# A change to a kernel

A Trainium2 kernel in Tile. Each change is traced through the code before it is run; then its result is given, and at the end why.

## The inputs

From the reference program:

~~~python
D_MODEL = 1024
BATCH = 1
SEQ = 2048
DEPTH = 2
N_A_LAYERS = DEPTH // 2
N_B_LAYERS = DEPTH - N_A_LAYERS
EPS = 1e-6
CHUNK = 128
A_WIDTH = 2 * D_MODEL
A_GROUP_WIDTH = 256
A_GROUPS = A_WIDTH // A_GROUP_WIDTH
HEAD_DIM = 128
DILATED_GROUPS = ((128, 1), (512, 4), (2048, 16))
N_GROUPS = len(DILATED_GROUPS)
Q_HEADS_PER_GROUP = D_MODEL // HEAD_DIM
KV_HEADS_PER_GROUP = 2
Q_PER_KV = Q_HEADS_PER_GROUP // KV_HEADS_PER_GROUP
N_Q_HEADS = N_GROUPS * Q_HEADS_PER_GROUP
N_KV_HEADS = N_GROUPS * KV_HEADS_PER_GROUP
B_WIDTH = Q_HEADS_PER_GROUP * HEAD_DIM
BAND = 128
kernel_name = "yoco_gmlp_dilated_hybrid"
_drawn_inputs = setup_inputs
def setup_inputs(seed: int = 0) -> dict:
    key = jax.random.key(seed)
    ks = jax.random.split(key, 24)
    nrm = lambda k, shape, sc: jax.random.normal(k, shape, jnp.float32) * sc
    D = D_MODEL
    return {
        "x": nrm(ks[0], (BATCH, SEQ, D), 1.0),
        "c": nrm(ks[1], (BATCH, D), 1.0),
        "a_ada_w": nrm(ks[2], (N_A_LAYERS, D, 3 * D), 0.5 * D ** -0.5),
        "a_ada_b": nrm(ks[3], (N_A_LAYERS, 3 * D), 0.01),
        "a_norm_g": 1.0 + nrm(ks[4], (N_A_LAYERS, D), 0.05),
        "a_w_in": nrm(ks[5], (N_A_LAYERS, D, 3 * A_WIDTH), D ** -0.5),
        "a_sgu_g": 1.0 + nrm(ks[6], (N_A_LAYERS, A_WIDTH), 0.05),
        "a_w_spatial": nrm(ks[7], (N_A_LAYERS, A_GROUPS, CHUNK, CHUNK), 0.5 * CHUNK ** -0.5),
        "a_b_spatial": 1.0 + nrm(ks[8], (N_A_LAYERS, A_GROUPS, CHUNK), 0.01),
        "a_w_out": nrm(ks[9], (N_A_LAYERS, A_WIDTH, D), A_WIDTH ** -0.5),
        "kv_ada_w": nrm(ks[10], (D, 2 * D), 0.5 * D ** -0.5),
        "kv_ada_b": nrm(ks[11], (2 * D,), 0.01),
        "kv_norm_g": 1.0 + nrm(ks[12], (D,), 0.05),
        "w_kv": nrm(ks[13], (D, 2 * N_KV_HEADS * HEAD_DIM), D ** -0.5),
        "k_norm_g": 1.0 + nrm(ks[14], (HEAD_DIM,), 0.05),
        "b_ada_w": nrm(ks[15], (N_B_LAYERS, D, 3 * D), 0.5 * D ** -0.5),
        "b_ada_b": nrm(ks[16], (N_B_LAYERS, 3 * D), 0.01),
        "b_norm_g": 1.0 + nrm(ks[17], (N_B_LAYERS, D), 0.05),
        "b_w_in": nrm(ks[18], (N_B_LAYERS, D, N_Q_HEADS * HEAD_DIM + B_WIDTH), D ** -0.5),
        "b_q_norm_g": 1.0 + nrm(ks[19], (N_B_LAYERS, HEAD_DIM), 0.05),
        "b_w_out": nrm(ks[20], (N_B_LAYERS, B_WIDTH, D), B_WIDTH ** -0.5),
    }
def setup_inputs(seed=0):
    import zlib
    import numpy as np
    out = dict(_drawn_inputs(seed))
    spreads = {}
    factors = {'a_ada_b': 8.0,
     'a_norm_g': 5.043,
     'a_sgu_g': 8.0,
     'a_b_spatial': 8.0,
     'kv_ada_b': 8.0,
     'kv_norm_g': 8.0,
     'k_norm_g': 8.0,
     'b_ada_b': 8.0,
     'b_norm_g': 8.0,
     'b_q_norm_g': 8.0}
    for name, (base, spread) in spreads.items():
        noise = np.random.default_rng([zlib.crc32(name.encode()), seed]).standard_normal(out[name].shape)
        drawn = base * np.exp(spread * noise) if base else spread * noise
        out[name] = __import__('jax').numpy.asarray(drawn.astype(out[name].dtype))
    for name, factor in factors.items():
        out[name] = (out[name] * factor).astype(out[name].dtype)
    return out
~~~

## The kernel

This version passes the check below. Parts that the changes do not touch are left out, as marked.

~~~python
from contextlib import ExitStack
import numpy as np
import concourse.bacc as bacc
import concourse.bass as bass
import concourse.tile as tile
from concourse import mybir
from concourse.bass_utils import run_bass_kernel_spmd
from concourse.masks import make_identity
from concourse._compat import with_exitstack
F32 = mybir.dt.float32
F32R = mybir.dt.float32r
AF = mybir.ActivationFunctionType
ALU = mybir.AluOpType
AX = mybir.AxisListType
P = 128
D = 1024
S = 2048
AW = 2048
NQ = 4
TPQ = 4
QT = TPQ * P
NT = S // P
KT = D // P
# ... lines 24 to 26 left out
BIG = 1.0e30
@with_exitstack
def trunk(ctx, tc, out, x, c, a_ada_w, a_ada_b, a_norm_g, a_w_in, a_sgu_g, a_w_spatial,
# ... lines 30 to 35 left out
    a_w_out = a_w_out[0]
# ... lines 37 to 40 left out
    wp = ctx.enter_context(tc.tile_pool(name="wp", bufs=8))
    rp = ctx.enter_context(tc.tile_pool(name="rp", bufs=5))
    ep = ctx.enter_context(tc.tile_pool(name="ep", bufs=6))
    bp = ctx.enter_context(tc.tile_pool(name="bp", bufs=2))
    sp = ctx.enter_context(tc.tile_pool(name="sp", bufs=4))
    tp = ctx.enter_context(tc.tile_pool(name="tp", bufs=8))
    ps = ctx.enter_context(tc.tile_pool(name="ps", bufs=4, space=bass.MemoryType.PSUM))
    dp = ctx.enter_context(tc.tile_pool(name="dp", bufs=1, space=bass.MemoryType.DRAM))
    cb = tc.alloc_tile_pool(name="cb", bufs=5)
    ap_ = None
    x1d = dp.tile([S, D], F32, name="x1d")
    kvd = dp.tile([S, 3, 512], F32, name="kvd")
    qd = [dp.tile([S, 2, 520], F32, name=f"qd{g}") for g in range(3)]
    od = [dp.tile([S, D], F32, name=f"od{g}") for g in range(3)]
    std = [dp.tile([S, 16], F32, name=f"std{g}") for g in range(3)]
    zd = dp.tile([S, D], F32, name="zd")
    gd = dp.tile([2, D], F32, name="gd")
# ... lines 58 to 63 stand in the diff
    fillers = []
    def fill(n):
        for _ in range(n):
            if not fillers:
                return
            g = fillers.pop(0)
            try:
                next(g)
                fillers.append(g)
            except StopIteration:
                pass
    rate = [0, 0]
    def tick(part=1.0):
        rate[1] += rate[0] * part
# ... lines 78 to 80 left out
    def drain():
        while fillers:
            fill(1)
    def evt(name, dt=F32):
        return ep.tile([P, 512], dt, tag="ev", name=name)
# ... lines 86 to 108 left out
        xt = cb.tile([P, D], F32, tag="xin", name=f"x_{t}")
# ... lines 110 to 130 left out
    nc.gpsimd.affine_select(dist, dist, pattern=[[-1, 256]], compare_op=ALU.is_ge,
                            fill=-BIG, base=P, channel_multiplier=1)
    nc.gpsimd.affine_select(dist, dist, pattern=[[1, 256]], compare_op=ALU.is_ge,
                            fill=-BIG, base=0, channel_multiplier=-1)
# ... lines 135 to 145 left out
                wt = cb.tile([P, 2, 512], F32, tag="xin", name=f"aw_{nm}{k}")
# ... lines 147 to 161 left out
        for _ in gen:
# ... lines 163 to 197 left out
        t = bp.tile([P, 512], F32, tag="bc", name=nm)
# ... lines 199 to 208 left out
    def wunits(w, k0, n0, nm, nk=KT, ordered=False):
        us = []
        for kk in range(nk):
            u = wp.tile([P, 2, 512], F32R, tag="w", name=f"w_{nm}{kk}")
            raw = rp.tile([P, 512], F32, tag="raw", name=f"raw_{nm}{kk}")
            ld = nc.sync.dma_start(raw, w[(k0 + kk) * P:(k0 + kk + 1) * P, n0:n0 + 512])
            last_ld[0] = ld
            if ordered:
                tc.keep_in_program_order(ld)
            split(u[:, 0, :], u[:, 1, :], raw)
            us.append(u)
        return us
    last_mm, last_ld = [None], [None]
    stores = []
    def store_late(n):
        for s in stores:
            s[0] += 1
        with tc.issue_after(last_ld[0].ins):
            while stores and stores[0][0] >= n:
                stores.pop(0)[1]()
    def mm3(pt, lh, ll, u, first, last, more=False):
        for a, w, f, e in ((lh, 0, first, False), (lh, 1, False, False), (ll, 0, False, last)):
            last_mm[0] = nc.tensor.matmul(pt, a, u[:, w, :], start=f, stop=e, skip_group_check=more)
    def whole(hh, hl):
        return lambda k: (hh[:, k, :], hl[:, k, :])
    def halves(ops, a, b):
        return lambda k: (ops[(a, b)[k // 4]][0][:, k % 4, :], ops[(a, b)[k // 4]][1][:, k % 4, :])
# ... lines 236 to 242 stand in the diff
            for pr in range(2):
                for t in (2 * pr, 2 * pr + 1):
                    if kh == 0:
                        pts[t] = pst(f"pd_{nm}_{t}", "d")
                for k in range(KT):
                    hi, lo = part(k)
                    for t in (2 * pr, 2 * pr + 1):
                        sl = slice(t * P, (t + 1) * P)
                        mm3(pts[t], hi[:, sl], lo[:, sl], us[k],
                            kh == 0 and k == 0, kh == len(hs) - 1 and k == KT - 1)
# ... lines 253 to 261 left out
    def combine_weights(blocks):
        todo = [(b, k) for b in blocks for k in range(4)]
        quads = {}
        def load(i):
            b, k = todo[i]
            w, n0 = block_of(b)
            q = quads[i] = []
            for r in range(2):
                t = cb.tile([P, 2, 512], F32, tag="xin", name=f"cw{b}{k}{r}")
                nc.sync.dma_start(t, w[(4 * r + k) * P:(4 * r + k + 1) * P, n0:n0 + D]
                                  .rearrange("p (c n) -> p c n", c=2))
                q += [t[:, c, :] for c in range(2)]
        def combine(i):
            t1, t3, t4, t2 = quads[i]
# ... lines 276 to 280 left out
        def store(i):
            b, k = todo[i]
            t1, t3, t4, t2 = quads.pop(i)
# ... lines 284 to 301 left out
    def presplit():
        us, raws = {}, {}
        for i in range(2 * KT + 2):
# ... lines 305 to 308 left out
                raws[i] = cb.tile([P, D], F32, tag="xin", name=f"rawo{n}{kk}")[:, 0:512]
                nc.sync.dma_start(raws[i], b_w_out[kk * P:(kk + 1) * P, n * 512:(n + 1) * 512])
            if 1 <= i <= 2 * KT:
                us[i - 1] = wp.tile([P, 2, 512], F32R, tag="w", name=f"wos{i - 1}")
# ... lines 313 to 315 left out
    def combine_out():
        for h in range(2):
            for k in range(4):
                q = []
                for r in range(2):
                    t = cb.tile([P, 2, 512], F32, tag="xin", name=f"co{h}{k}{r}")
                    nc.sync.dma_start(t, a_w_out[(8 * h + 4 * r + k) * P:(8 * h + 4 * r + k + 1) * P, :]
                                      .rearrange("p (c n) -> p c n", c=2))
                    q += [t[:, c, :] for c in range(2)]
                yield
                yield
                t1, t3, t4, t2 = q
                def keep(*todo):
                    us = []
                    for i, t in todo:
                        u = wp.tile([P, 2, 512], F32R, tag="w", name=f"cs{h}{k}{i}")
                        split(u[:, 0, :], u[:, 1, :], t)
                        us.append((i, u))
                    yield
                    for i, u in us:
                        nc.sync.dma_start(wtd[h, i, k], u.bitcast(F32))
                yield from keep((4, t1), (5, t4))
                yield from keep((6, t2))
                for o, a, b in ((t1, t3, t1), (t3, t2, t3), (t2, t2, t1), (t4, t4, t2)):
                    nc.gpsimd.tensor_tensor(o, a, b, ALU.subtract)
                yield
                yield
                yield from keep((0, t1), (1, t2))
                yield from keep((2, t3), (3, t4))
        made[0] = True
    def y_parts(mt):
        return [{"11": m[:, 0:4, 0:256], "12": m[:, 4:8, 0:256],
                 "21": m[:, 0:4, 256:512], "22": m[:, 4:8, 256:512]} for m in mt]
    def y_op(Q, n):
        return big.tile([P, 2, 2, 4, 256], F32R, tag="big", name=f"yo{Q}{n}")
    def y_sums(f):
# ... lines 352 to 368 stand in the diff
                if h:
                    store_late(0)
                todo = [(k, i) for k in range(4) for i in range(2)]
                if h in rows:
                    todo.sort(key=lambda ki: ki[1])
                for n, (k, i) in enumerate(todo):
                    sl = slice(i * P, (i + 1) * P)
                    mm3(pts[i], ops[a][:, h, 0, k, sl], ops[a][:, h, 1, k, sl], us[k],
                        first and h + k == 0, h == 1 and k == 3, True)
                    if n % 2 == 0:
                        continue
                    if at and at[0] == 4 * h + n // 2:
                        with tc.issue_after(last_mm[0].ins):
                            at[1]()
                    tick(0.2857)
            nxt.append(then())
# ... lines 385 to 388 left out
        def add(o, p, q):
            for i in range(2):
                nc.vector.tensor_tensor(o[i][:, 0:512], p[i], q[i][:, 0:512], ALU.add)
# ... lines 392 to 412 left out
        w = [rp.tile([P, 512], F32, tag="raw", name=f"ow{Q}{i}") for i in range(2)]
# ... lines 414 to 429 left out
    def sum_tile(nm):
        return tp.tile([P, 520], F32, tag="st", name=f"st_{nm}")
    def dense_s(ops, b, nm, evac):
# ... lines 433 to 436 left out
        w, n0 = block_of(b)
        src = {"11": (w, 0, n0), "21": (w, 4, n0), "22": (w, 4, n0 + 512)}
        src.update({f"t{i + 1}": (wt[b][i], 0, 0) for i in range(4)})
        def product(pts, a, w, first):
            us = wunits(*src[w], f"{nm}{w}_", 4)
            store_late(5)
            hh, hl = ops[a]
            for k in range(4):
                for i in range(2):
                    sl = slice(i * P, (i + 1) * P)
                    mm3(pts[i], hh[:, k, sl], hl[:, k, sl], us[k], first and k == 0, k == 3, True)
                tick(0.2857)
            job = jobs.pop(0) if jobs else None
            if job:
                with tc.issue_after(last_ld[0].ins):
                    job()
        def tmp(n):
            return [sum_tile(f"{nm}{n}{i}") for i in range(2)]
        def add(o, p, q):
            for i in range(2):
                nc.vector.tensor_tensor(o[i][:, 0:512], p[i], q[i][:, 0:512], ALU.add)
        product(x, "11", "11", True)
        u2 = tmp("u")
# ... lines 460 to 482 left out
    def dense_s2(ops, bs, nm, evac, late):
        x, y = ([pst(f"pd_{nm}{c}{i}", "d") for i in range(2)] for c in "ab")
        def weights(b, w):
            m_, n0 = block_of(b)
            src = {"11": (m_, 0, n0), "21": (m_, 4, n0), "22": (m_, 4, n0 + 512)}
            src.update({f"t{i + 1}": (wt[b][i], 0, 0) for i in range(4)})
            return wunits(*src[w], f"{nm}{b}{w}_", 4)
        def product(pts, a, b, w, first, us=None):
            us = us or weights(b, w)
            store_late(5)
            hh, hl = ops[a]
            for k in range(4):
                for i in range(2):
                    sl = slice(i * P, (i + 1) * P)
                    mm3(pts[i], hh[:, k, sl], hl[:, k, sl], us[k], first and k == 0, k == 3, True)
                tick(0.2857)
# ... lines 499 to 505 left out
        def add(o, p, q):
            for i in range(2):
                nc.vector.tensor_tensor(o[i][:, 0:512], p[i], q[i][:, 0:512], ALU.add)
        def put(b, r, src, n):
            for i in range(2):
                evac(b, i + r, src[i], n)
# ... lines 512 to 514 left out
        ready = weights(b0, "t4")
# ... lines 516 to 530 left out
        for b in bs:
# ... lines 532 to 538 left out
            product(x, "s3", b, "t3", True)
# ... lines 540 to 542 left out
            put(b, 2, w[b], 0)
            product(y, "s1", b, "t1", True)
            add(v, y, v)
            put(b, 2, v, 1)
            add(u[b], y, u[b])
            product(x, "s4", b, "22", True)
            add(u[b], x, u[b])
            put(b, 0, u[b], 1)
# ... lines 551 to 572 stand in the diff
                for w_, h_, s_, e_ in ((0, hi, first and k == 0, False), (0, lo, False, False),
                                       (1, hi, False, k == 3)):
# ... lines 575 to 601 stand in the diff
        src = {"11": (m_, 0, n0), "21": (m_, 4, n0), "22": (m_, 4, n0 + 512)}
        src.update({f"t{i + 1}": (wt[b][i], 0, 0) for i in range(4)})
        u = [sum_tile(f"{nm}u{i}")[:, 0:512] for i in range(4)]
# ... lines 605 to 607 left out
        def add(o, pt, p):
            nc.vector.tensor_tensor(o, pt, p, ALU.add)
        def c11(t, pt):
            put(t, 0, pt, evt(f"{nm}a{t}"), pt)
        def add_u(t, pt):
            add(u[t], pt, u[t])
        def add_w(t, pt):
            w.append(sum_tile(f"{nm}w{t}")[:, 0:512])
# ... lines 616 to 627 left out
        for a, q, first, take in (("11", "11", True, copy), ("12", "21", False, c11), ("s2", "t2", True, add_u),
                                  ("s1", "t1", True, add_w), ("s4", "22", False, c12),
                                  ("s3", "t3", True, c22), ("22", "t4", False, c21)):
            us = wunits(*src[q], f"{nm}{q}_", 4)
# ... lines 632 to 648 left out
    def make_h(H, half, aff, ops):
        Q = 2 * H + half
# ... lines 651 to 667 left out
        for pr in range(2):
            tok = slice(pr * 256, pr * 256 + 256)
            for k2 in range(0, KT, 2):
                pt = pst(f"pt_a{Q}{pr}{k2}").rearrange("p (k t) -> p k t", k=2)
                h = evt(f"h_a{Q}{pr}{k2}").rearrange("p (k t) -> p k t", k=2)
                for kk in range(2):
# ... lines 674 to 677 left out
                    nc.vector.tensor_scalar(h[:, kk, :], pt[:, kk, :], aff[0][:, k:k + 1], aff[1][:, k:k + 1],
                                            ALU.mult, ALU.add)
                nc.sync.dma_start(hd[H][half, :, k2:k2 + 2, tok], h)
                if ops:
                    hi, lo = (o[:, k2 % 4:k2 % 4 + 2, tok] for o in ops[k2 // 4])
                    nc.scalar.activation(hi, h, AF.Copy)
# ... lines 684 to 699 stand in the diff
                add(f["12"], f["12"], f["11"], ALU.add)
                keep("s4", k, f["12"])
                keep("s3", k, f["11"])
                if H:
                    keep("22", k, f["22"])
            else:
                add(f["21"], f["21"], f["22"], ALU.add)
                add(f["11"], f["21"], f["11"], ALU.subtract)
                keep("s2", k, f["11"])
                keep("s1", k, f["21"])
# ... lines 710 to 737 left out
    def make_ops(ops, keep, nm):
        def put(name, js, src):
            hi, lo = ops[name][0][:, js, :], ops[name][1][:, js, :]
            nc.scalar.activation(hi, src, AF.Copy)
            nc.vector.tensor_tensor(lo, src, hi.bitcast(F32), ALU.subtract)
        for j in (0, 2):
# ... lines 744 to 748 left out
            s1 = evt(f"s1_{nm}{j}").rearrange("p (k t) -> p k t", k=2)
# ... lines 750 to 777 left out
        nc.scalar.activation(junk, dst, AF.Square, accum_out=sqv[:, 8 * H + t, j:j + 1])
        stores.append([0, lambda: nc.sync.dma_start(vd[H][t * P:(t + 1) * P, j * 512:(j + 1) * 512], dst)])
    def begin(aff):
        w = a_ada_w[0].rearrange("(k p) (s n) -> p k s n", p=P, s=3)
        ops = {n: op_tile(f"a0{n}") for n in ("11", "12")}
# ... lines 783 to 796 left out
        def add(c, k):
            if k == 0:
                accs[c] = evt(f"acc_a{c}").rearrange("p (h n) -> p h n", h=2)
                return nc.vector.tensor_scalar(accs[c], aws[c][:, 0], sc[:, 0:1], None, ALU.mult)
            return nc.vector.scalar_tensor_tensor(accs[c], aws[c][:, k], sc[:, k:k + 1], accs[c],
                                                  ALU.mult, ALU.add)
# ... lines 803 to 842 left out
        def product(k, t):
            return nc.tensor.matmul(pts[t], hf[:, k, t * P:(t + 1) * P], ws[k // 2][:, k % 2, :],
                                    start=k == 0, stop=k == KT - 1)
# ... lines 846 to 864 left out
        last = scale(1)
        transposes(0, (0,))
        with tc.issue_after(last.ins):
            for k in range(KT):
                last = add(0, k)
        busy(30)
        squares(2)
        with tc.issue_after(last.ins):
            last = affine(0)
# ... lines 874 to 877 left out
        with tc.issue_after(last.ins):
# ... lines 879 to 881 left out
            last = scale(3)
        for c in range(4):
# ... lines 884 to 897 left out
            if more:
                with tc.issue_after(last.ins):
                    for k in range(0 if c else 2, KT):
                        last = add(c + 1, k)
            for i, (k, t) in enumerate(todo):
# ... lines 903 to 905 left out
                if i == (3 if c == 0 else 5) and more:
                    with tc.issue_after(mm.ins), tc.issue_after(last.ins):
                        last = affine(c + 1)
# ... lines 909 to 920 left out
    def plain_v(half, j, parts, ends=()):
        def ev(t, pt):
# ... lines 923 to 927 left out
    def layer_in(H, ops, ends):
        if H == 0:
# ... lines 930 to 934 left out
            drain()
# ... lines 936 to 939 left out
                    ops.update({n: op_tile(f"a0{n}") for n in ("s1", "s2")})
# ... lines 941 to 948 left out
        else:
            def sums(second, *names):
                ops.update({n: op_tile(f"a1{n}") for n in names})
                for _ in sums_h(1, ops, second):
                    pass
            while not {4, 5} <= combined:
                fill(1)
            for b in (4, 5):
                dense_v(1, b, ops, lambda t, n, src, dst, junk, b=b: v_put(1, t, 2 * (b - 4) + n, src, dst, junk),
                        {} if b == 5 else {"11": lambda: sums(False, "s2", "s1"),
                                           "21": lambda: sums(True, "s4", "s3", "22")})
        store_late(0)
        t8 = slice(8 * H, 8 * H + 8)
# ... lines 962 to 969 stand in the diff
            for half in range(2):
                v = wp.tile([P, 4, 256], F32, tag="w", name=f"vc{H}{g}{half}")
                nc.sync.dma_start(v, vd[H][half * QT:(half + 1) * QT, g * 256:(g + 1) * 256]
                                  .rearrange("(c p) e -> p c e", p=P))
                for c in range(4):
                    i = 8 * H + 4 * half + c
# ... lines 976 to 982 stand in the diff
                    nc.tensor.matmul(pm[:, c * P:(c + 1) * P], vch[half][:, c, i * P:(i + 1) * P],
                                     wst[:, g, :], start=True, stop=True)
                m = mt[i, half] = sum_tile(f"mt{H}_{e}{half}")[:, 0:512]
                nc.vector.scalar_tensor_tensor(
# ... lines 987 to 1012 stand in the diff
            while not made[0]:
                fill(1)
            for n, src in (("11", "11"), ("12", "12")):
                yo[n] = y_op(Q, n)
                for h in range(2):
                    split(yo[n][:, h, 0], yo[n][:, h, 1], fs[h][src])
            for f in fs:
                y_sums(f)
        else:
            for h in range(2):
                yh, yl = bigr(f"yh{Q}{h}"), bigr(f"yl{Q}{h}")
                for e in range(0, KT, 2):
                    split(yh[:, e:e + 2, :], yl[:, e:e + 2, :], mt[h][:, e:e + 2, :])
                yT.append(whole(yh, yl))
# ... lines 1027 to 1035 left out
        def done(t, n, tmp):
# ... lines 1037 to 1040 left out
            if seen[t] == 2:
# ... lines 1042 to 1050 left out
                if fast and t == 0:
                    xn = big.tile([P, TPQ, D], F32, tag="big", name=f"xn{Q}")
                    xs.extend(xn[:, i, :] for i in range(TPQ))
                nc.vector.tensor_scalar(xs[t] if fast else xts[t], xts[t], r[:, 0:1], None, ALU.mult)
        xs = []
        seen = [0] * TPQ
        ahead_kv = None
        first = lambda: norm_T2((xs or xts)[0:2], 0, hk, keep, f"b{Q}_1_")
        if fast:
            gbs = [bcast(gd[0:1, n * 512:(n + 1) * 512], f"ga{Q}{n}") for n in range(2)]
            def ev(t, n, a, b):
                tmp = evt(f"xo{Q}_{n}_{t}")
                if b is not None:
                    nc.vector.tensor_tensor(tmp, a, b, ALU.add)
# ... lines 1065 to 1071 stand in the diff
            gb = bcast(gd[0:1, n * 512:(n + 1) * 512], f"ga{Q}{n}")
            def ev(t, pt, n=n, gb=gb):
                tmp = evt(f"xo{Q}_{n}_{t}")
# ... lines 1075 to 1081 stand in the diff
        sq = sum_tile(f"hs_{nm}") if held else evt(f"hs_{nm}")
        nc.scalar.activation(sq[:, 0:w], pt[:, 0:w], AF.Square)
        s4 = sp.tile([P, 16], F32, tag="sq", name=f"s4_{nm}")
# ... lines 1085 to 1087 left out
        nc.vector.tensor_tensor(sq[:, 0:w].rearrange("p (h d) -> p h d", d=P),
                                pt[:, 0:w].rearrange("p (h d) -> p h d", d=P),
                                r[:, 0:nh].unsqueeze(2).broadcast_to([P, nh, P]), ALU.mult)
        return sq
    def wide_attention():
        for _ in range(6):
# ... lines 1094 to 1096 left out
        yield from attend([(2, b) for b in range(16)], lead=9, skew=2)
    def proj_B(Q, hk, hb, keep, rest, ahead, ready):
# ... lines 1099 to 1127 left out
        def q_block(g):
            def ev(t, src, n):
# ... lines 1130 to 1141 left out
                nc.gpsimd.tensor_tensor(src[:, 512:516], s4[:, 4:8],
                                        slopes[:, g * 8 + n * 4:g * 8 + n * 4 + 4], ALU.mult)
                stores.append([4 if Q == NQ - 1 and g == 2 else 0,
                               lambda: nc.sync.dma_start(qd[g][rows(t), n, :], src)])
            dense_s(hb, g, f"q{Q}{g}", ev)
        def z_block(_):
            def ev(t, src, n):
                held = Q == NQ - 1 and (t, n) not in ((0, 0), (1, 0))
                zt = src[:, 0:512] if held else evt(f"zb{n}{Q}_{t}")
                nc.scalar.activation(zt, src[:, 0:512], AF.Silu)
                put = lambda: nc.sync.dma_start(zd[rows(t), n * 512:(n + 1) * 512], zt)
                if Q == NQ - 1:
                    stores.append([-100 if held else 3, put])
                else:
# ... lines 1156 to 1162 stand in the diff
            pass
        if ops in fillers:
            fillers.remove(ops)
        while 2 not in combined:
            fill(1)
        q_block(2)
        if Q == NQ - 1:
            drain()
            kvr[0] = big.tile([P, 4, D], F32, tag="big", name="kvr")
            fillers.append(wide_attention())
            rate[0] = 9.2
        kv_block(0)
        if Q < NQ - 1:
# ... lines 1176 to 1214 left out
    def att_kv(g, b):
        prev, nk, _ = geom(g, b)
        if kvr[0] is None:
            kv = wp.tile([P, 2, 512], F32, tag="w", name=f"kv{g}_{b}")
        else:
            kv = ring(f"kv{g}_{b}").rearrange("p (b c) -> p b c", b=2)
# ... lines 1221 to 1229 left out
        g, b, kh = u["id"]
        _, nk, _ = geom(g, b)
# ... lines 1232 to 1235 left out
                    nc.tensor.transpose(pk[:, h, j, :], u["kv"][:, j, h, 0, :], ident)
# ... lines 1237 to 1257 left out
    def att_2(u):
        g, b, kh = u["id"]
        _, nk, hp = geom(g, b)
        w = nk * P
        u["pr"] = []
        for c in range(nk):
# ... lines 1264 to 1266 left out
            else:
                nm = f"pr{g}_{b}_{kh}{c}"
                pr = (sum_tile(nm)[:, 0:512].rearrange("p (h j) -> p h j", h=hp) if u["alt"] else
                      ap_.tile([P, hp, w], F32, tag="pr", name=nm))
# ... lines 1271 to 1299 left out
            if u["wrap"]:
# ... lines 1301 to 1305 left out
                nc.gpsimd.affine_select(prev, prev, pattern=[[0, hp], [1, P]], compare_op=ALU.is_gt,
                                        fill=0.0, base=0, channel_multiplier=-1)
                nc.gpsimd.tensor_tensor(own, own, prev, ALU.add)
    def att_3(u):
        g, b, kh = u["id"]
        _, nk, hp = geom(g, b)
# ... lines 1312 to 1340 left out
    def att_4(u):
        g, b, kh = u["id"]
        _, nk, hp = geom(g, b)
        if g == 0:
# ... lines 1345 to 1347 left out
            nc.vector.tensor_tensor(l1, l1, e1, ALU.mult)
            nc.vector.tensor_tensor(l0, l0, l1, ALU.add)
        po = pst(f"po{g}_{b}_{kh}")
        for h in range(4):
            for j in range(nk):
                nc.tensor.matmul(po[:, h * P:(h + 1) * P], u["pT"][h // hp][:, h % hp, j, :],
                                 u["kv"][:, j, kh, 1, :], start=j == 0, stop=j == nk - 1)
        ot = evt(f"ot{g}_{b}_{kh}")
        if g == 0:
            for h in range(4):
                hs = slice(h * P, (h + 1) * P)
                nc.vector.scalar_tensor_tensor(ot[:, hs], u["o1"][:, hs], stat[1][:, b, kh * 4 + h:kh * 4 + h + 1],
                                               po[:, hs], ALU.mult, ALU.add)
# ... lines 1361 to 1374 stand in the diff
              for g, b in blocks for kh in range(2)]
        def load(i):
            if i < len(us):
                g, b, kh = us[i]["id"]
                if kh == 0:
                    us[i]["kv"] = us[i + 1]["kv"] = att_kv(g, b)
                us[i]["qt"] = att_q(g, b, kh)
        def put():
            while outs:
                outs.pop(0)()
        load(0)
        for _ in range(lead):
            yield
        for i in range(len(us) + 2 + skew):
            for k, st in ((2 + skew, att_4), (1 + skew, att_3), (1, att_2), (0, att_1)):
                if k == 2 + skew:
                    put()
                if 0 <= i - k < len(us):
                    if k == 0:
                        load(i + 1)
                        if i % 2:
                            us[i]["kT"] = us[i - 1]["kT"]
                    st(us[i - k])
                    yield
                else:
                    yield
        put()
    sw = wst.rearrange("p (a g) (t c) -> p a (g t) c", a=4, c=16)
    def finish():
# ... lines 1404 to 1406 left out
        def weights(t0, t1):
            ts_ = slice(t0, t1)
            if t0 == 0:
                nc.sync.dma_start(std[2].rearrange("(i r) c -> i r c", r=16), stat[2])
                yield
                nc.sync.dma_start(st2, std[2].rearrange("(b i) c -> i b c", i=P))
                yield
                yield
            m_, d_ = mn[:, ts_], den[:, ts_]
            e_ = [st[:, ts_, 0:8] for st in (stat[0], st2)]
            l_ = [st[:, ts_, 8:16] for st in (stat[0], st2)]
            nc.vector.tensor_tensor(m_, e_[0], e_[1], ALU.min)
            for e in e_:
                nc.vector.tensor_tensor(e, m_, e, ALU.subtract)
            yield
            for e in e_:
                nc.scalar.activation(e, e, AF.Exp)
            yield
            for e, l in zip(e_, l_):
                nc.vector.tensor_tensor(l, l, e, ALU.mult)
            nc.vector.tensor_tensor(d_, l_[0], l_[1], ALU.add)
            nc.vector.reciprocal(d_, d_)
            for e in e_:
                nc.vector.tensor_tensor(e, e, d_, ALU.mult)
        def load(t):
            rw = slice(t * P, (t + 1) * P)
            tile_ = (lambda nm: wp.tile([P, D], F32, tag="w", name=nm)) if t else ring
            og = {}
            for g in (0, 2):
                og[g] = tile_(f"og{t}_{g}")
                nc.sync.dma_start(og[g], od[g][rw, :])
            if t == 1:
                og["z"] = [rp.tile([P, 512], F32, tag="raw", name=f"zt1_{n}") for n in range(2)]
                for n in range(2):
                    nc.sync.dma_start(og["z"][n], zd[rw, n * 512:(n + 1) * 512])
            else:
                og["z"] = tile_(f"zt{t}")
                nc.sync.dma_start(og["z"], zd[rw, :])
            return og
        def prepare(t, og):
# ... lines 1447 to 1450 left out
            for h in range(8):
                hs = slice(h * P, (h + 1) * P)
                nc.vector.scalar_tensor_tensor(y[:, hs], og[2][:, hs], st2[:, t, h:h + 1], y[:, hs],
                                               ALU.mult, ALU.add)
            if t == 1:
                for n in range(2):
                    ns = slice(n * 512, (n + 1) * 512)
                    nc.vector.tensor_tensor(y[:, ns], y[:, ns], og["z"][n], ALU.mult)
            else:
                nc.gpsimd.tensor_tensor(y, y, og["z"], ALU.mult)
# ... lines 1461 to 1473 stand in the diff
            yb = ybs[t] = big.tile([P, 2, KT, P], F32R, tag="big", name=f"yb{t}")
            for q in range(2):
                py = pst(f"pyb{t}_{q}").rearrange("p (k t) -> p k t", k=4)
# ... lines 1477 to 1480 left out
                nc.vector.tensor_tensor(yb[:, 1, ks, :], py, yb[:, 0, ks, :].bitcast(F32), ALU.subtract)
        fs = first()
        fillers.append(fs)
# ... lines 1484 to 1493 stand in the diff
        ys[1] = prepare(1, ogs[1])
        ogs.update({t: load(t) for t in (2, 3)})
        store_late(-200)
        for t in range(NT):
            rw = slice(t * P, (t + 1) * P)
            yb = ybs[t]
            for n in range(2):
                ns = slice(n * 512, (n + 1) * 512)
                xr = rp.tile([P, 512], F32, tag="raw", name=f"xr1{t}_{n}")
                nc.sync.dma_start(xr, x1d[rw, ns])
                pt = pst(f"pf{t}_{n}", "d")
                if n and t + 1 < NT:
                    make_yb(t + 1)
                    if t + 2 < NT:
                        ys[t + 2] = prepare(t + 2, ogs[t + 2])
# ... lines 1509 to 1514 stand in the diff
                    w_ = wo[n, k // 4][:, k % 4]
                    nc.tensor.matmul(pt, yb[:, 0, k, :], w_[:, 0, :], start=k == 0, stop=False)
                    nc.tensor.matmul(pt, yb[:, 0, k, :], w_[:, 1, :], start=False, stop=False)
                    nc.tensor.matmul(pt, yb[:, 1, k, :], w_[:, 0, :], start=False, stop=k == KT - 1)
                    tick(0.125)
                while ends_:
                    ends_.pop(0)()
                o_ = rp.tile([P, 512], F32, tag="raw", name=f"of{t}_{n}")
                nc.vector.tensor_tensor(o_, pt, gb[n], ALU.mult)
                nc.gpsimd.tensor_tensor(o_, o_, xr, ALU.add)
                ends_.append(lambda rw=rw, ns=ns, o_=o_: nc.sync.dma_start(out[rw, ns], o_))
        while ends_:
            ends_.pop(0)()
    affa, affk, affb = (tuple(cp.tile([P, KT], F32, name=f"aff{n}{i}") for i in range(2))
                        for n in "akb")
    def rest_of_ada():
        yield from ada_gate(a_ada_w[0], a_ada_b, 0, "ga")
        yield from ada_affine(affk, kv_ada_w, late["kb"], late["kg"], "k")
        yield from ada_affine(affb, b_ada_w[0], late["bb"], late["bg"], "b")
# ... lines 1534 to 1546 stand in the diff
    ops, ends = begin(affa)
    late_constants()
    spatial_weights()
    mt = None
    for Q in range(NQ):
        H = Q // 2
        if Q % 2 == 0:
# ... lines 1554 to 1568 stand in the diff
                fillers.append(next_h())
                rate[0] = 1.7
            else:
                drain()
                nxt["fin"] = finish()
                next(nxt["fin"])
# ... lines 1575 to 1582 stand in the diff
_INS = ("x", "c", "a_ada_w", "a_ada_b", "a_norm_g", "a_w_in", "a_sgu_g", "a_w_spatial",
        "a_b_spatial", "a_w_out", "kv_ada_w", "kv_ada_b", "kv_norm_g", "w_kv", "k_norm_g",
        "b_ada_w", "b_ada_b", "b_norm_g", "b_w_in", "b_q_norm_g", "b_w_out")
_OUTS = (((1, S, D), np.float32),)
def kernel(**inputs):
    arrays = {f"in_{n}_dram": np.asarray(inputs[n]) for n in _INS}
    w = np.asarray(inputs["a_w_in"])[0].reshape(2, 4, P, 3, 8, 2, P)[:, :, :, (0, 2)]
    w_uz = np.ascontiguousarray(w.transpose(3, 4, 0, 5, 2, 1, 6)).reshape(2, 8, 4, P, 4, P)
    arrays["in_w_uz_dram"] = w_uz
    nc = bacc.Bacc("TRN2", target_bir_lowering=False, num_devices=1, dynamic_dma_scratch_size=256)
    ins = [nc.dram_tensor(f"in_{n}_dram", np.asarray(inputs[n]).shape,
                          mybir.dt.from_np(np.asarray(inputs[n]).dtype),
                          kind="ExternalInput").ap() for n in _INS]
    ins.append(nc.dram_tensor("in_w_uz_dram", w_uz.shape, mybir.dt.from_np(w_uz.dtype),
                              kind="ExternalInput").ap())
    outs = [nc.dram_tensor(f"out_{i}_dram", shape, mybir.dt.from_np(np.dtype(dt)),
                           kind="ExternalOutput").ap() for i, (shape, dt) in enumerate(_OUTS)]
# ... lines 1600 to 1603 left out
~~~

## The check

Each version is built for the chip and then run in the instruction-level simulator with its race detector on. The run must end, and the outputs must be finite and agree with the reference within bounds. A version can fail by a data race, a semaphore race, a deadlock, NaN or inf, wrong values, a read of memory that it has not written, or a refusal by the build. The simulator fills memory that was never written with NaN and refuses most reads of bytes that still belong to an earlier tile. Tile gives a tile its slot at its first write; tiles of one tag take their slots in the order in which the code first writes them, while other ready work may be reordered; a deadlock over slots is found when the kernel is built.

## Change 1, to the kernel above

~~~diff
--- before.py
+++ after.py
@@ -58,6 +58,7 @@
     wod = dp.tile([2, KT, P, 2, 512], F32, name="wod")
     hd = [dp.tile([2, P, KT, QT], F32, name=f"hd{h}") for h in range(2)]
     vd = [dp.tile([2 * QT, AW], F32, name=f"vd{h}") for h in range(2)]
+    cd = dp.tile([2, KT, 4, P, 512], F32, name="cd")
     yd = [dp.tile([P, 2 * KT, QT], F32, name=f"yd{q}") for q in range(NQ)]
     wtd = dp.tile([2, 7, 4, P, 2, 512], F32, name="wtd")
     wt = [[dp.tile([512, 512], F32, name=f"wt{b}_{i}") for i in range(4)] for b in range(6)]
@@ -236,7 +237,7 @@
     def dense(hs, w, n0, nm, evac, early=None, ready=None):
         pts = {}
         for kh, part in enumerate(hs):
-            us = wunits(w, kh * KT, n0, f"{nm}_{kh}_") if ready is None else ready
+            us = wunits(w, kh * KT, n0, f"{nm}_{kh}_") if ready is None or kh else ready
             if len(us) < KT:
                 us = us + wunits(w, len(us), n0, f"{nm}_{kh}b_", KT - len(us))
             store_late(0)
@@ -352,17 +353,19 @@
         nc.vector.tensor_tensor(f["21"], f["21"], f["22"], ALU.add)
         nc.vector.tensor_tensor(f["11"], f["21"], f["11"], ALU.subtract)
         nc.vector.tensor_tensor(f["12"], f["12"], f["11"], ALU.subtract)
-    def dense_o(Q, ops, fs, evac, hook, after):
+    place = {"t1": 0, "t2": 1, "t3": 2, "t4": 3, "11": 4, "21": 5, "22": 6}
+    def o_weights(Q, w, h):
+        us = []
+        for k in range(4):
+            u = wp.tile([P, 2, 512], F32R, tag="w", name=f"w_o{Q}{w}{h}_{k}")
+            last_ld[0] = nc.sync.dma_start(u.bitcast(F32), wtd[h, place[w], k])
+            us.append(u)
+        return us
+    def dense_o(Q, ops, fs, evac, hook, after, begun):
         x, y = ([pst(f"pd_o{Q}{c}{i}", "d") for i in range(2)] for c in "ab")
-        place = {"t1": 0, "t2": 1, "t3": 2, "t4": 3, "11": 4, "21": 5, "22": 6}
         def weights(w, h):
-            us = []
-            for k in range(4):
-                u = wp.tile([P, 2, 512], F32R, tag="w", name=f"w_o{Q}{w}{h}_{k}")
-                last_ld[0] = nc.sync.dma_start(u.bitcast(F32), wtd[h, place[w], k])
-                us.append(u)
-            return us
-        nxt = []
+            return o_weights(Q, w, h)
+        nxt = [begun] if begun else []
         def product(pts, a, w, first, then, at=None, rows=()):
             for h in range(2):
                 us = nxt.pop() if nxt else weights(w, h)
@@ -551,22 +554,36 @@
             x, y = y, x
     def gate_block(H, g, kind, ops, put):
         nm = f"{'uz'[kind]}{H}{g}"
+        order = ("11", "t2", "t1", "21", "t3", "22", "t4")
         raw = {}
-        for i in (0, 1, 3, 2):
-            n = ("11", "12", "21", "22")[i]
-            raw[n] = rp.tile([P, 4, P], F32, tag="raw", name=f"raw_{nm}{n}")
-            last_ld[0] = nc.sync.dma_start(raw[n], w_uz[kind, g, i])
-        raw["t1"], raw["t2"] = (bp.tile([P, 4, P], F32, tag="bc", name=f"{nm}t{i}") for i in "12")
-        nc.gpsimd.tensor_tensor(raw["t1"], raw["12"], raw["11"], ALU.subtract)
-        nc.gpsimd.tensor_tensor(raw["t2"], raw["22"], raw["t1"], ALU.subtract)
-        raw["t3"] = raw["12"]
-        nc.gpsimd.tensor_tensor(raw["t3"], raw["22"], raw["12"], ALU.subtract)
+        def load(n, pool, tag, src):
+            raw[n] = pool.tile([P, 4, P], F32, tag=tag, name=f"raw_{nm}{n}")
+            last_ld[0] = nc.sync.dma_start(raw[n], src.rearrange("p (k c) -> p k c", k=4) if len(src.shape) == 2 else src)
+        if H == 0:
+            for i in (0, 1, 3, 2):
+                pool, tag = (rp, "raw") if i in (0, 2) else (ep, "ev")
+                load(("11", "12", "21", "22")[i], pool, tag, w_uz[kind, g, i])
+            raw["t1"], raw["t2"] = (bp.tile([P, 4, P], F32, tag="bc", name=f"{nm}t{i}") for i in "12")
+            def less(o, a, b):
+                nc.vector.tensor_tensor(raw[o], raw[a], raw[b], ALU.subtract)
+                i = int(o[1]) - 1
+                stores.append([0, lambda t=raw[o]: nc.sync.dma_start(
+                    cd[kind, g, i].rearrange("p (k c) -> p k c", k=4), t)])
+            less("t1", "12", "11")
+            less("t2", "22", "t1")
+            raw["t3"] = raw["12"]
+            less("t3", "22", "12")
+        else:
+            for j, n in enumerate(order):
+                pool, tag = (bp, "bc") if j in (3, 6) else (rp, "raw")
+                src = cd[kind, g, int(n[1]) - 1] if n[0] == "t" else w_uz[kind, g, 2 * int(n[0]) + int(n[1]) - 3]
+                load(n, pool, tag, src)
         def product(pt, a, w, first):
             u = wp.tile([P, 2, 4, P], F32R, tag="w", name=f"w_{nm}{w}")
             split(u[:, 0], u[:, 1], raw[w])
-            if w == "21":
+            if w == "21" and H == 0:
                 raw["t4"] = raw["21"]
-                nc.gpsimd.tensor_tensor(raw["t4"], raw["21"], raw["t2"], ALU.subtract)
+                less("t4", "21", "t2")
             store_late(1)
             hi, lo = ops[a]
             for k in range(4):
@@ -575,27 +592,27 @@
                     last_mm[0] = nc.tensor.matmul(pt, u[:, w_, k, :], h_[:, k, :], start=s_, stop=e_,
                                                   skip_group_check=True)
                 tick(0.25)
+        def add(o, a, b):
+            nc.vector.tensor_tensor(o, a, b, ALU.add)
         x, y, s, t = (pst(f"pd_{nm}{i}", "d") for i in "xyst")
         product(x, "11", "11", True)
-        u2 = sum_tile(f"{nm}u")[:, 0:512]
+        u2, w = (sum_tile(f"{nm}{i}")[:, 0:512] for i in "uw")
         nc.scalar.activation(u2, x, AF.Copy)
         product(y, "s2", "t2", True)
-        nc.vector.tensor_tensor(u2, y, u2, ALU.add)
+        add(u2, y, u2)
+        product(s, "s1", "t1", True)
+        add(w, s, u2)
         product(x, "12", "21", False)
-        put(0, 0, x, None)
-        product(s, "s1", "t1", True)
-        w = sum_tile(f"{nm}w")[:, 0:512]
-        nc.vector.tensor_tensor(w, s, u2, ALU.add)
+        put(0, 0, x)
         product(t, "s3", "t3", True)
-        nc.vector.tensor_tensor(w, t, w, ALU.add)
-        put(1, 1, w, w)
+        add(y, t, w)
+        put(1, 1, y)
         product(s, "s4", "22", False)
-        c = evt(f"{nm}c")
-        nc.vector.tensor_tensor(c, s, u2, ALU.add)
-        put(1, 0, c, c)
+        add(s, s, u2)
+        put(1, 0, s)
         product(t, "22", "t4", False)
-        nc.vector.tensor_tensor(u2, t, u2, ALU.add)
-        put(0, 1, u2, u2)
+        add(t, t, u2)
+        put(0, 1, t)
     def dense_v(H, b, ops, put, after):
         nm = f"v{H}{b}"
         m_, n0 = block_of(b)
@@ -684,16 +701,23 @@
                     nc.gpsimd.tensor_tensor(lo, h, hi.bitcast(F32), ALU.subtract)
                 yield
     def sums_h(H, ops, second):
-        def load(n, k):
-            t = sum_tile(f"f{H}{second}{n}{k}")[:, 0:QT]
-            half, c = int(n[0]) - 1, int(n[1]) - 1
-            nc.sync.dma_start(t, hd[H][half, :, 4 * c + k, :])
-            return t
+        def load(ns, k):
+            if H:
+                t = cb.tile([P, 2, QT], F32, tag="xin", name=f"f{H}{second}{ns}{k}")
+                ts = [t[:, i, :] for i in range(2)]
+            else:
+                ts = [sum_tile(f"f{H}{second}{n}{k}")[:, 0:QT] for n in ns]
+            for n, t in zip(ns, ts):
+                half, c = int(n[0]) - 1, int(n[1]) - 1
+                nc.sync.dma_start(t, hd[H][half, :, 4 * c + k, :])
+                f[n] = t
         def keep(n, k, src):
             split(ops[n][0][:, k, :], ops[n][1][:, k, :], src)
         add = lambda o, a, b, op: nc.vector.tensor_tensor(o, a, b, op)
         for k in range(4):
-            f = {n: load(n, k) for n in (("11", "21", "12", "22") if second else ("21", "22", "11"))}
+            f = {}
+            for ns in (("11", "21"), ("12", "22")) if second else (("21", "22"), ("11",)):
+                load(ns, k)
             if second:
                 add(f["11"], f["11"], f["21"], ALU.subtract)
                 add(f["12"], f["12"], f["22"], ALU.subtract)
@@ -962,8 +986,11 @@
         nc.vector.tensor_reduce(rvs[:, t8], sqv[:, t8, :], AX.X, ALU.add)
         nc.gpsimd.tensor_scalar(rvs[:, t8], rvs[:, t8], 1.0 / AW, EPS, ALU.mult, ALU.add)
         nc.gpsimd.tensor_tensor(rvs[:, t8], rvs[:, t8], mhalf[:, 0:8], ALU.pow)
-        rate[0] = 1.25 if H == 0 else 1.65
+        rate[0] = 0.65 if H == 0 else 1.7
         if H:
+            nonlocal ap_
+            cb.release()
+            ap_ = ctx.enter_context(tc.tile_pool(name="ap", bufs=2, reuse_waits="tile"))
             fillers.append(locals_of((0, 1)))
         for g in range(8):
             vch = []
@@ -976,7 +1003,7 @@
                     nc.scalar.activation(v[:, c, :], v[:, c, :], AF.Copy, scale=rvs[:, i:i + 1])
                 vch.append(v)
             mt = {}
-            def put_u(i, half, src, dst):
+            def put_u(i, half, src):
                 e = 2 * g + i
                 pm = pst(f"pm{H}_{e}{half}")
                 for c in range(4):
@@ -987,26 +1014,40 @@
                     m.rearrange("p (c t) -> p c t", t=P), pm.rearrange("p (c t) -> p c t", t=P),
                     late["sgu"][:, e:e + 1], late["b_s"][:, g, :].unsqueeze(1).broadcast_to([P, TPQ, P]),
                     ALU.mult, ALU.add)
-                dst = evt(f"u{H}_{e}{half}") if dst is None else dst
-                nc.scalar.activation(dst, src, AF.Gelu_apprx_tanh)
-                nc.vector.tensor_tensor(m, m, dst, ALU.mult)
-            def put_z(i, half, src, dst):
+                nc.scalar.activation(src, src, AF.Gelu_apprx_tanh)
+                nc.vector.tensor_tensor(m, src, m, ALU.mult)
+            def put_z(i, half, src):
                 m = mt[i, half]
-                dst = evt(f"z{H}_{2 * g + i}{half}") if dst is None else dst
-                nc.scalar.activation(dst, src, AF.Silu)
-                nc.vector.tensor_tensor(m, m, dst, ALU.mult)
+                nc.scalar.activation(src, src, AF.Silu)
+                nc.vector.tensor_tensor(m, src, m, ALU.mult)
                 stores.append([0, lambda e=2 * g + i: nc.sync.dma_start(yd[2 * H + half][:, e, :], m)])
             gate_block(H, g, 0, ops, put_u)
             gate_block(H, g, 1, ops, put_z)
         store_late(0)
     def load_y(Q):
         mt = [big.tile([P, KT, QT], F32, tag="big", name=f"y{Q}{h}") for h in range(2)]
-        for h in range(2):
-            for a, b in ((0, 4), (4, 6), (6, 8)):
-                nc.sync.dma_start(mt[h][:, a:b, :], yd[Q][:, 8 * h + a:8 * h + b, :])
-        return mt
+        def part(h, a, b):
+            nc.sync.dma_start(mt[h][:, a:b, :], yd[Q][:, 8 * h + a:8 * h + b, :])
+        return mt, part
     def layer_out(Q, mt):
         yT, yo = [], {}
+        begun = None
+        if Q % 2 == 0:
+            mt, part = mt
+            if Q == 0:
+                part(0, 0, 4)
+                part(0, 4, 8)
+                begun = wunits(a_w_out, 0, 0, f"o{Q}0_0_")
+                part(1, 0, 4)
+                part(1, 4, 6)
+                part(1, 6, 8)
+            else:
+                part(0, 0, 4)
+                part(1, 0, 4)
+                begun = o_weights(Q, "11", 0)
+                part(0, 4, 8)
+                part(1, 4, 6)
+                part(1, 6, 8)
         fast = Q >= 1
         fs = y_parts(mt)
         if fast:
@@ -1065,7 +1106,7 @@
                 nc.vector.tensor_tensor(tmp, a if b is None else tmp, gbs[n], ALU.mult)
                 done(t, n, tmp)
             ahead_kv = dense_o(Q, yo, fs, ev, (6, lambda: (operands(), first())),
-                               lambda: wunits(w_kv, 0, 1024, f"kv{Q}2_0_", 4))
+                               lambda: wunits(w_kv, 0, 1024, f"kv{Q}2_0_", 4), begun)
         else:
             operands()
         for n in range(0 if fast else 2):
@@ -1075,7 +1116,7 @@
                 nc.vector.tensor_tensor(tmp, pt, gb, ALU.mult)
                 done(t, n, tmp)
             dense(yT, a_w_out, n * 512, f"o{Q}{n}", ev,
-                  {(1, 2): first} if n else None)
+                  {(1, 2): first} if n else None, None if n else begun)
         return hk, hb, keep, lambda: (norm_T2((xs or xts)[2:4], 1, hk, keep, f"b{Q}_3_"), store_late(0)), ahead_kv
     def head_norm_store(pt, nh, nm, held=False):
         w = nh * P
@@ -1156,7 +1197,7 @@
                     put()
             dense_s(hb, 3, f"z{Q}b", ev)
         ops = make_ops(hb, keep, f"b{Q}")
-        rate[0] = 1.7 if Q < 3 else 5.0
+        rate[0] = 1.7 if Q < 3 else 3.4
         kv_block(2, {(0, 2): lambda: (rest(), fillers.insert(0, ops))}, ready)
         kv_block(1)
         for _ in ops:
@@ -1361,14 +1402,15 @@
         else:
             evac_copy(ot, po)
         outs.append(lambda: nc.sync.dma_start(blk_rows(od[g], g, b)[:, kh * 512:(kh + 1) * 512], ot))
-    def attend_local(Q, wrap=False, alt=False):
+    def attend_local(Q, wrap=False, alt=False, both=True):
         bs = range(4 * Q, 4 * Q + 4)
         yield from attend([(1, b) for b in bs], wrap, int(alt), 1 + (wrap or alt), wrap or alt)
         v = stat[1][:, 4 * Q:4 * Q + 4, :]
         nc.sync.dma_start(std[1].rearrange("(n i r) c -> i n r c", n=4, r=4)[:, Q], v)
         yield
         nc.sync.dma_start(v, std[1].rearrange("(b i) c -> i b c", i=P)[:, 4 * Q:4 * Q + 4])
-        yield from attend([(0, b) for b in bs], wrap, 3, 1 + (wrap or alt), wrap or alt)
+        if both:
+            yield from near(Q, wrap, alt)
     outs = []
     def attend(blocks, wrap=False, lead=0, skew=1, alt=False):
         us = [{"id": (g, b, kh), "wrap": wrap and geom(g, b)[1] == 2, "alt": alt and kh == 1}
@@ -1461,13 +1503,16 @@
             return y
         ogs, ys, ybs, ends_ = {}, {}, {}, []
         def first():
-            yield from weights(0, NT - TPQ)
+            yield from weights(0, NT - 2 * TPQ)
             ogs[0] = load(0)
             yield
             yield
             yield
             ys[0] = prepare(0, ogs[0])
-        def last():
+        def last(reached):
+            yield from near(NQ - 2, False, True)
+            yield from weights(NT - 2 * TPQ, NT - TPQ)
+            reached.append(1)
             yield from attend_local(NQ - 1, False, True)
             yield from weights(NT - TPQ, NT)
         def make_yb(t):
@@ -1484,10 +1529,11 @@
         rate[0] = 2.0
         yield
         drain()
-        local = last()
+        reached = []
+        local = last(reached)
         next(local)
         fillers.append(local)
-        rate[0] = 5.0
+        rate[0] = 8.0
         ogs[1] = load(1)
         with tc.issue_after(last_mm[0].ins):
             make_yb(0)
@@ -1509,6 +1555,8 @@
                     if t + 3 == NT - TPQ:
                         drain()
                         ogs[t + 3] = load(t + 3)
+                    while t + 4 == NT - 2 * TPQ and not reached:
+                        fill(1)
                     if t + 4 < NT and t + 4 != NT - TPQ:
                         ogs[t + 4] = load(t + 4)
                 for k in range(KT):
@@ -1534,13 +1582,15 @@
     def side_work():
         yield from delayed(rest_of_ada())
         yield from combine_weights((2, 1, 0, 3))
-        yield from combine_out()
         yield from delayed(ada_gate(b_ada_w[0], b_ada_b, 1, "gb"))
+    def more_side_work():
         yield from combine_weights((4, 5))
         yield from presplit()
     def locals_of(qs):
         for q in qs:
             yield from attend_local(q, True)
+    def near(Q, wrap, alt):
+        yield from attend([(0, b) for b in range(4 * Q, 4 * Q + 4)], wrap, 3, 1 + (wrap or alt), wrap or alt)
     def next_h():
         yield from make_h(1, 0, affa, (ops["11"], ops["12"]))
         yield from make_h(1, 1, affa, None)
@@ -1554,15 +1604,23 @@
             layer_in(H, ops, ends)
             mt = load_y(Q)
         if Q == 3:
-            fillers.append(locals_of((2,)))
-        rate[0] = (1.6, 1.6, 1.0, 3.1)[Q]
+            fillers.append(attend_local(2, True, False, False))
+        if Q == 0:
+            drain()
+            fillers.append(combine_out())
+        if Q == 1:
+            fillers.append(more_side_work())
+        rate[0] = (3.0, 1.0, 1.5, 2.3)[Q]
         hk, hb, keep, rest, ahead_kv = layer_out(Q, mt)
         if Q == 2:
             drain()
         nxt = {}
         def ahead(Q=Q):
             if Q % 2 == 0:
-                nxt["y"] = load_y(Q + 1)
+                nxt["y"], part = load_y(Q + 1)
+                for h in range(2):
+                    for a in (0, 4):
+                        part(h, a, a + 4)
             elif Q == 1:
                 ops.clear()
                 ops.update({n: op_tile(f"a1{n}") for n in ("11", "12")})
@@ -1575,8 +1633,6 @@
         proj_B(Q, hk, hb, keep, rest, ahead, ahead_kv)
         if Q == 1:
             drain()
-            cb.release()
-            ap_ = ctx.enter_context(tc.tile_pool(name="ap", bufs=2, reuse_waits="tile"))
         mt = nxt.get("y")
     for _ in nxt["fin"]:
         pass
~~~

### Trace

1. Hunks, in order.
- `cd`: a new DRAM tile for gate combinations.
- `dense`: `ready` is used only for `kh == 0`.
- `dense_o`: `place` and `o_weights` are hoisted, and `begun` seeds `nxt`.
- `gate_block`: H=0 spreads raws over `raw`, `ev` and `bc`, moves subtractions to VectorE and stores them to `cd`; H=1 loads seven raws. Products are reordered, and sums land in PSUM.
- `sums_h`: H=1 pairs its loads in `xin`.
- `layer_in`: `cb` is released and `ap_` opened here; `put_u`/`put_z` work in place in PSUM.
- `load_y`/`layer_out`: part loads, with weights between them.
- Fillers: `combine_out` and `more_side_work` move to Q=0 and Q=1, and rates change.
- Attention: `near` is split off, and Q=2's group 0 moves into `last`.

2. Does H=1 read the right `cd` bytes? `less` writes `cd[kind, g, int(o[1]) - 1]` for t1 to t4, for g 0..7 and both kinds, inside `[2, KT, 4, P, 512]`. H=1 reads `int(n[1]) - 1` from the same places. For raws `2 * int(n[0]) + int(n[1]) - 3` gives 11→0, 21→2, 22→3. "12" is not loaded and no product names it. Each entry gets age 0, the next `store_late(1)` makes it 1 and issues it; the last `t4` is appended just before that call. `lambda t=raw[o]` binds the tile. Every store precedes H=1's load in the code, on a tracked DRAM tile.

3. In-place combinations. `raw["t3"] = raw["12"]`, computed after t1 has read "12". `t4` overwrites "21" after its `split`, and t2 is still in `bc`. The operands are SBUF tiles from partition 0, legal for VectorE.

4. Raw slots. H=0 takes 2 `raw` (of 5), 2 `ev` (of 6) and 2 `bc` (of 2). H=1 takes 11, t2, t1, t3, 22 in `raw`, exactly 5, and 21, t4 in `bc`, exactly 2. Load order equals product order, so for its slot block n+1's k-th load waits only for a split made in block n. The yd stores queue behind their own block's last load, and no split uses a slot that a yd store holds. The `[P,4,P]` tiles are 2 KiB per partition, as the tags already hold.

5. PSUM arithmetic. x takes 11·11, is copied to u2, then gains 12·21 with start False: x is complete. y takes s2·t2, u2 = y + u2. s takes s1·t1, w = s + u2. t takes s3·t3; `add(y, t, w)` gives the old second-stage w, now in y, whose old value was already consumed. s gains s4·22 and then u2; t gains 22·t4 and then u2. Since w and c are written elsewhere, s and t still hold pure partial sums when accumulation resumes. These equal the old `c`, `w` and `u2`.

6. Legality there. The Trainium skill's PSUM page states that a VectorE instruction may take at most one tensor input from PSUM, and that writes from ScalarE and VectorE need 4-byte dtypes. `add(y, t, w)` has t in PSUM and w in SBUF; `tensor_tensor(m, src, m)` has src in PSUM only; everything is fp32. Four "d" banks are held in first-write order x, y, s, t, and their last readers follow the order x, y, s, t, so the next block's allocation drains forward. For `st`, w is now released before m(1,1) is written, so the peak is no higher.

7. `cb` lifetime. Could a `cb` tile be needed after release? Its printed users are the ada and x loads, `combine_weights`, `presplit`, `combine_out`, and now `sums_h` at H=1. The last runs in `dense_v`'s hooks, before `cb.release()`. `more_side_work` enters at Q=1 and the `drain()` after `proj_B` ends it. `ap_` is first needed by `locals_of((0, 1))`, appended after the pool opens. `nonlocal ap_` precedes any use in that function, and `att_2` reads the shared variable.

8. `sums_h` at H=1: pair ("11","21"), then ("12","22"): 2 of 5 `xin` slots per k, each half written by its DMA. The lone ("11",) leaves half a tile unwritten, and f never points to it.

9. `begun` at Q=0: eight `w` tiles fill all eight slots. They are freed only in the `pr = 1` pass, while `combine_out`'s ticks in `pr = 0` ask for more. PE's `pr = 1` matmuls need those same resident weights and y operands split earlier, so PE advances and frees slots. The old code also called `wunits` for eight tiles ahead of these loops. For kh=1, `ready is None or kh` loads anew. n=1 passes None.

10. `begun` at Q=2: four tiles of `place["11"]`, h=0. The first product's name is in lines left out; the sibling routines begin with "11". `wtd` is complete, as Q=1 spun on `made[0]`. Attention holds at most three kv tiles: loaded at step 2b-1, last read at 2b+5, the new load coming after `att_4`. 4 + 3 = 7 of 8.

11. y handling. Q even unpacks a tuple from `load_y`; Q odd receives `nxt["y"]`, the list alone. Parts 0-4 and 4-8, or 4-6 and 6-8, cover all eight columns for both h.

12. Fillers on `xin`. At Q=1 `more_side_work` may overlap `next_h`, whose loads are in lines left out; if `make_h` holds several x tiles across yields beside the quads, five slots could be tight. `combine_out` is about 64 yields, and Q=0's layer-out at rate 3.0 and then `proj_B` at rate 1.7 should exhaust it before Q=1. The printed lines show no cycle.

13. Late attention. `attend_local(2, True, False, False)` does group 1 and its stat reload; the Q=3 `drain()` in `proj_B` ends it. `last` then runs `near(2)`, `weights(8, 12)`, sets `reached`, then Q=3 and `weights(12, 16)`. `first` now covers only 0..7. Does any `load` of od[0] rows 8..11 precede their stores? At t=4, `while t + 4 == NT - 2 * TPQ and not reached: fill(1)` stands before `load(8)`, and `attend` ends with `put()`. `prepare(8)` comes at t=6. `load(12)` is skipped at t=8 and made after `drain()` at t=9. st2 is loaded once, whole, in `weights(0, 8)`. The spin ends, since `local` sits in fillers until `reached`.

14. Weighing. No fault is found on a printed line. The riskiest new access is the read of od[0] rows 8..11, closed by the `reached` loop; the PSUM in-place sums close by step 5. What remains is a slot deadlock over `xin` or `w` in unseen lines. The forecast is a pass.

Verdict before the run: it passes the check (chance of passing: 73 in 100).

### Result

The version passed the check. It also gave the right result on a Trainium2 chip.

## Why change 1 passed

A near version was refused by the build:

~~~text
AssertionError: tensor_tensor: in0 and in1 cannot both be in PSUM; an instruction reads at most one non-scalar input from PSUM (copy one to SBUF first)
  line 1604, in trunk: layer_in(H, ops, ends)
  line 1024, in layer_in: gate_block(H, g, 0, ops, put_u)
  line 608, in gate_block: add(y, t, y)
  line 596, in add: nc.vector.tensor_tensor(o, a, b, ALU.add)
~~~

From that version to this one:

~~~diff
--- before.py
+++ after.py
@@ -597,14 +597,14 @@
         x, y, s, t = (pst(f"pd_{nm}{i}", "d") for i in "xyst")
         product(x, "11", "11", True)
+        u2, w = (sum_tile(f"{nm}{i}")[:, 0:512] for i in "uw")
+        nc.scalar.activation(u2, x, AF.Copy)
         product(y, "s2", "t2", True)
-        u2 = sum_tile(f"{nm}u")[:, 0:512]
-        nc.scalar.activation(u2, x, AF.Copy)
         add(u2, y, u2)
         product(s, "s1", "t1", True)
-        add(y, s, u2)
+        add(w, s, u2)
         product(x, "12", "21", False)
         put(0, 0, x)
         product(t, "s3", "t3", True)
-        add(y, t, y)
+        add(y, t, w)
         put(1, 1, y)
         product(s, "s4", "22", False)
@@ -987,5 +987,5 @@
         nc.gpsimd.tensor_scalar(rvs[:, t8], rvs[:, t8], 1.0 / AW, EPS, ALU.mult, ALU.add)
         nc.gpsimd.tensor_tensor(rvs[:, t8], rvs[:, t8], mhalf[:, 0:8], ALU.pow)
-        rate[0] = 0.9 if H == 0 else 1.7
+        rate[0] = 0.65 if H == 0 else 1.7
         if H:
             nonlocal ap_
~~~

The easiest place to break was `gate_block`'s sum for the (1, 1) quarter, now that results stay in PSUM for `put_z` and `put_u` to use in place. The passing code writes `add(w, s, u2)`, with `w` a `sum_tile` slice in SBUF, and later `add(y, t, w)`: only `t` comes from PSUM, and `y` is just the output.

The near version wrote `add(y, s, u2)` and then `add(y, t, y)`. Its first line is legal (one PSUM input), but it parks the partial sum in PSUM, so the second has `t` and `y` both there. The build stopped at that call: "in0 and in1 cannot both be in PSUM".

The rule is in both the message and the Trainium skill's PSUM page, which adds that on trn2 the second PSUM input reads as zeros with no error; that was not run here. The other additions pair one bank with `u2`, and the last multiply pairs `src` in PSUM with `m` in SBUF.

`w` also leaves `s` untouched, so `product(s, "s4", "22", False)` continues on the bare s1·t1 sum; `add(s, s, u2)` comes only after that product.

The trace in hindsight. Step 6 decided it: it tests `add(y, t, w)` against the one-PSUM-input rule, the rule that stopped the near version. Step 5 errs in "Since w and c are written elsewhere": the changed code has no `c`; only `w` keeps an early sum off `s`, which is overwritten in place after its last product. Its conclusion stands. Recounts agree: five `raw` and two `bc` at H=1, 64 yields in `combine_out`, `load(8)` at t=4, `load(12)` at t=9.

Step 12 rested on left-out loads and a guess that `combine_out` is exhausted before Q=1; step 10 guessed `dense_o`'s first product. The pass settles the `xin` and `w` deadlock doubts for this build; the correct chip run supports the values.

To carry over. When a change keeps sums in PSUM instead of SBUF, check each VectorE two-input instruction for at most one PSUM input, and check that no bank is overwritten before its last accumulating matmul.
